# A change to a kernel

A Trainium2 kernel in Tile. Each change is traced through the code before it is run; then its result is given, and at the end why.

## The inputs

From the reference program:

~~~python
D_MODEL = 1024
BATCH = 1
SEQ = 256
DEPTH = 2
HEAD_DIM = 64
MOBA_HEADS = 8
SB_HEADS = 8
MOBA_WIDTH = MOBA_HEADS * HEAD_DIM
SB_WIDTH = SB_HEADS * HEAD_DIM
ATTN_IN = 3 * (MOBA_WIDTH + SB_WIDTH)
ATTN_OUT = MOBA_WIDTH + SB_WIDTH
MOBA_BLOCK = 256
MOBA_TOPK = 3
MOBA_Q_CHUNK = 32
SB_Q_BLOCK = 128
ROPE_THETA = 500000.0
ROPE_DIMS = HEAD_DIM // 4
GDN_HEADS = 8
GDN_HEAD_DIM = 128
GDN_WIDTH = GDN_HEADS * GDN_HEAD_DIM
GDN_IN = 4 * GDN_WIDTH + 2 * GDN_HEADS
GDN_CONV = 4
GDN_CHUNK = 64
FFN_HIDDEN = -(-8 * D_MODEL // (3 * 256)) * 256
N_EVEN = (DEPTH + 1) // 2
N_ODD = DEPTH // 2
EPS = 1e-6
CTX_LEN = 256
GRID_W = 64
D_FF = 2816
N_MOD = 9
D_MIX = 1024
F_GROUPS = 4
F_GROUP_DIM = 64
F_W = F_GROUPS * F_GROUP_DIM
CONV_HEADS = 4
CONV_HEAD_DIM = 64
CONV_W = CONV_HEADS * CONV_HEAD_DIM
CONV_K = 3
MLA_HEADS = 8
QK_NOPE = 64
QK_ROPE = 32
V_DIM = 64
Q_LORA = 384
KV_LORA = 256
MLA_OUT = MLA_HEADS * V_DIM
ROPE_BASE = 10000.0
AXIS_ROPE = QK_ROPE // 2
Q_BLOCK = 128
def setup_inputs(seed=0):
    out = dict(first_inputs(seed))
    for name, value in second_inputs(seed + 1).items():
        if name != "x":
            out[name + "_2"] = value
    return out
def setup_inputs(seed=0):
    import zlib
    import numpy as np
    out = dict(_drawn_inputs(seed))
    spreads = {}
    factors = {'norm_mix_g': 2.749,
     'gdn_norm_g': 4.95,
     'ctx_2': 3.817,
     'ffn1_norm_2': 8.0,
     'mix_norm_2': 5.676,
     'q_norm_2': 38.927,
     'kv_norm_2': 41.057,
     'ffn2_norm_2': 42.153,
     'final_norm_2': 8.129}
    for name, (base, spread) in spreads.items():
        noise = np.random.default_rng([zlib.crc32(name.encode()), seed]).standard_normal(out[name].shape)
        drawn = base * np.exp(spread * noise) if base else spread * noise
        out[name] = jnp.asarray(drawn.astype(out[name].dtype))
    for name, factor in factors.items():
        out[name] = (out[name] * factor).astype(out[name].dtype)
    return out
~~~

## The kernel

This version passes the check below. Parts that the changes do not touch are left out, as marked.

~~~python
import math
from contextlib import ExitStack
import numpy as np
import concourse.bass as bass
import concourse.tile as tile
from concourse import mybir
F32 = mybir.dt.float32
F32R = mybir.dt.float32r
I32 = mybir.dt.int32
AF = mybir.ActivationFunctionType
OP = mybir.AluOpType
AX = mybir.AxisListType
T = 256
D = 1024
KT = D // 128
FT = 2816 // 128
EPS = 1e-6
MODS_IN, MODS_OUT = 6, 10
THIRDS = [(0, 8), (8, 15), (15, 22)]
UNIT = 1024
NEG = -1.0e30
LOG_SET = "natural_log_exp_and_others"
SILU_SET = "silu_and_others"
ATTN_SCALE = 96.0 ** -0.5
def _mods(name, l, ch):
    return [("mod", (name, l, ch, kt), [(name, l, kt * 128, ch * 1024, 1024)]) for kt in range(KT)]
def _cols(key, name, l, c0, w=128, kts=KT):
    return ("mat", key, [(name, l, kt * 128, c0, w) for kt in range(kts)])
def _rows(key, name, l, m, k0, k1):
    return ("mat", key, [(name, l, k * 128, m * 128, 128) for k in range(k0, k1)])
def _spread(units, mods, every):
    out, mods = mods[:3], mods[3:]
    for i, u in enumerate(units):
        out.append(u)
        if i % every == every - 1 and mods:
            out.append(mods.pop(0))
    return out + mods
def _evenly(units, mods, a, b):
    n = len(units) - a - b
    out, k = [], 0
    for i, u in enumerate(units):
        out.append(u)
        while k < len(mods) and i >= a + k * n // len(mods):
            out.append(mods[k])
            k += 1
    return out
def _ffn_units(key, win, wout, l):
    u = []
    for t, (j0, j1) in enumerate(THIRDS):
        for j in range(j0, j1):
            u.append(_cols((key, "g", j), win, l, j * 128))
            u.append(_cols((key, "u", j), win, l, 2816 + j * 128))
        for m in range(KT):
            u.append(_rows((key, "o", t, m), wout, l, m, j0, j1))
    return u
# ... lines 56 to 69 left out
def plan():
    def A(l, *chs):
        return sum([_mods("ada_w", l, c) for c in chs], [])
    def B(l, *chs):
        return sum([_mods("w_mod_2", l, c) for c in chs], [])
# ... lines 75 to 98 left out
    u += _evenly(_ffn_units(("f", 1), "ffn_w_in", "ffn_w_out", 1), B(0, 1, 2), MODS_IN, MODS_OUT)
    u += _evenly(_ffn_units(("f1", 0), "ffn1_w_in_2", "ffn1_w_out_2", 0), B(0, 3, 4, 5, 6, 7), MODS_IN, MODS_OUT)
    u += _spread(_mix_units(0), B(0, 8), 2)
    u += _evenly(_ffn_units(("f2", 0), "ffn2_w_in_2", "ffn2_w_out_2", 0), B(1, 0, 1, 2, 3), MODS_IN, MODS_OUT)
    u += _evenly(_ffn_units(("f1", 1), "ffn1_w_in_2", "ffn1_w_out_2", 1), B(1, 4, 5, 6, 7), MODS_IN, MODS_OUT)
    u += _spread(_mix_units(1), B(1, 8), 2)
    u += _ffn_units(("f2", 1), "ffn2_w_in_2", "ffn2_w_out_2", 1)
    return u
PLAN = plan()
WIDTH = [sum(b[4] for b in x[2]) for x in PLAN]
OFFS = np.concatenate([[0], np.cumsum([w * 128 for w in WIDTH])]).tolist()
WTOTAL = OFFS[-1]
def pack_weights(inp):
# ... lines 112 to 117 left out
    arr["w_kr"] = np.tile(inp["w_in_2"][:, :, 1664:1696], (1, 1, 4))
# ... lines 119 to 128 left out
    for (kind, key, blocks), w, o in zip(PLAN, WIDTH, OFFS):
        v = out[o:o + 128 * w].reshape(128, w)
        c = 0
        for name, l, r0, c0, cw in blocks:
            a = arr[name] if l is None else arr[name][l]
            v[:, c:c + cw] = a[r0:r0 + 128, c0:c0 + cw]
            c += cw
    return out
def _vec(v):
    return np.ascontiguousarray(v.reshape(-1, 128).T)
COLS = {}
def _col_plan():
    o = 0
    for name, n in (("norm_mix_g", 16), ("norm_ffn_g", 16), ("ada_b", 96), ("final_norm_g", 8),
                    ("gdn_conv", 96), ("gdn_norm_g", 1), ("a_log", 1), ("dt", 1), ("c", 8),
                    ("b_mod_2", 144), ("ffn1_norm_2", 16), ("mix_norm_2", 16), ("ffn2_norm_2", 16),
                    ("final_norm_2", 8), ("conv_w_2", 12), ("q_norm_2", 6), ("kv_norm_2", 4),
                    ("c_2", 8), ("c_ctx_2", 8), ("inv_freq", 1)):
        COLS[name] = (o, n)
        o += n
    return o
NCOL = _col_plan()
def pack_cols(i):
    def pad(v):
        p = np.zeros((128, 1), np.float32)
        p[:v.size, 0] = v
        return p
    def lay(v):
        return np.concatenate([_vec(v[l]) for l in range(v.shape[0])], axis=1)
# ... lines 158 to 162 left out
    parts = {
        "norm_mix_g": lay(i["norm_mix_g"]), "norm_ffn_g": lay(i["norm_ffn_g"]), "ada_b": lay(i["ada_b"]),
        "final_norm_g": _vec(i["final_norm_g"]), "gdn_conv": conv1, "gdn_norm_g": _vec(i["gdn_norm_g"][0]),
        "a_log": pad(i["gdn_a_log"][0]), "dt": pad(i["gdn_dt_bias"][0]), "c": _vec(i["c"][0]),
        "b_mod_2": lay(i["b_mod_2"]), "ffn1_norm_2": lay(i["ffn1_norm_2"]), "mix_norm_2": lay(i["mix_norm_2"]),
        "ffn2_norm_2": lay(i["ffn2_norm_2"]), "final_norm_2": _vec(i["final_norm_2"]), "conv_w_2": conv2,
        "q_norm_2": lay(i["q_norm_2"]), "kv_norm_2": lay(i["kv_norm_2"]), "c_2": _vec(i["c_2"][0]),
# ... lines 170 to 172 left out
def constants():
# ... lines 174 to 188 left out
    st = np.where(p[:, None] < p[None, :], 0.0, NEG)
# ... lines 190 to 219 left out
    for g in range(2):
        s = slice(64 * g, 64 * g + 64)
        dd[s, 64 * g:64 * g + 64] = np.cos(ad) / 128.0
        dd[s, 128 + 64 * g:128 + 64 * g + 64] = np.sin(ad) / 128.0
# ... lines 224 to 229 left out
    c["rope2"] = np.concatenate([np.tile(np.cos(ang), (4, 1)), np.tile(np.sin(ang), (4, 1))], 1)
    return {k: np.ascontiguousarray(v.astype(np.float32)) for k, v in c.items()}
CONST = constants()
CONST_GROUPS = (("ident", "ones", "triu"),
# ... lines 234 to 236 left out
    def __init__(self, hi, lo):
        self.hi, self.lo = hi, lo
PHASES = {
    "attn": {"h": (512, 8), "qz": (512, 6), "v": (512, 4), "u": (256, 4), "og": (512, 8), "pz": (768, 3),
             "sm": (512, 2), "e": (768, 1), "pt": (768, 1), "tab": (512, 1), "t": (256, 2)},
    "ffn1": {"h": (512, 8), "t": (256, 4), "s": (256, 3), "hid": (512, 11), "macc": (1024, 2)},
    "ffn2": {"h": (512, 16), "t": (256, 4), "s": (512, 2), "hid": (512, 18), "macc": (1024, 2)},
    "gdn": {"h": (512, 8), "t": (256, 2), "qk": (512, 5), "v": (256, 5), "at": (384, 4), "lt": (384, 4),
            "vb": (256, 4), "dec": (384, 2), "kb": (256, 1), "m": (512, 2), "dt": (512, 3), "d": (512, 2),
            "y": (512, 2), "uu": (512, 2), "os": (512, 4), "ga": (256, 3)},
    "mix": {"h": (512, 18), "t": (256, 2), "raw": (512, 6), "tmp": (512, 4), "o": (512, 8), "p": (512, 2),
            "pt": (512, 2), "ru": (256, 1)},
}
LEAD = 2
TAIL = 3
class Builder:
    RAW, RAWM, SPL = 6, 3, 5
    LOOK, LOOKS = 12, 3
    def __init__(self, tc, es, a):
        self.tc, self.nc, self.a = tc, tc.nc, a
        def pool(name, bufs=1, **k):
            return es.enter_context(tc.tile_pool(name=name, bufs=bufs, **k))
        self.cp = pool("const")
        self.xp = pool("x")
        self.rp = pool("raw", self.RAW)
        self.rm = pool("rawm", self.RAWM)
        self.sp = pool("spl", self.SPL)
        self.np_ = pool("norm")
        self.sm = pool("small", 4)
        self.pp = pool("psum", space=bass.MemoryType.PSUM)
        self.pos = self.pd = self.ps = 0
        self.raw, self.spl = {}, {}
        self.mod = {}
        self.unsettled = None
        self.nt = 0
        self.pes = None
    def phase(self, name):
        if self.pes is not None:
            self.pes.close()
        self.pes = ExitStack()
        if name:
            self.tags = PHASES[name]
            self.wp = self.pes.enter_context(self.tc.tile_pool(name=name, bufs=1, reuse_waits="tile"))
    def t(self, tag, n=None, dt=F32):
        self.nt += 1
        c, b = self.tags[tag]
        return self.wp.tile([128, n or c], dt, name=f"{tag}_{self.nt}", tag=tag, bufs=b)
    def col(self, n):
        self.nt += 1
        return self.sm.tile([128, n], F32, name=f"s{self.nt}", tag="s")
    def keep(self, n, name):
        return self.cp.tile([128, n], F32, name=name)
    def nrm(self, tag, n, bufs):
        self.nt += 1
        return self.np_.tile([128, n], F32, name=f"{tag}_{self.nt}", tag=tag, bufs=bufs)
    def psum(self, tag, bufs):
        self.nt += 1
        return self.pp.tile([128, 512], F32, name=f"p{tag}_{self.nt}", tag=tag, bufs=bufs)
    def mm(self):
        return self.psum("mm", 3)
    def ax(self):
        return self.psum("ax", 3)
    def pump(self):
        nc = self.nc
        while self.pd < min(len(PLAN), self.pos + self.LOOK):
            kind, n, i = PLAN[self.pd][0], WIDTH[self.pd], self.pd
            p, tag = (self.rm, "rawm") if kind == "mod" else (self.rp, "raw")
            t = p.tile([128, UNIT], F32, name=f"r{i}", tag=tag)
            nc.sync.dma_start(t[:, :n], self.a["w"][OFFS[i]:OFFS[i] + 128 * n].rearrange("(p c) -> p c", p=128))
            self.raw[i] = t
            self.pd += 1
        ahead, i = 0, self.pos
        while i < self.pd and ahead < self.LOOKS:
            if PLAN[i][0] == "mat":
                ahead += 1
                if i >= self.ps:
                    n = WIDTH[i]
                    r = self.raw.pop(i)
                    h = self.sp.tile([128, UNIT], F32R, name=f"h{i}", tag="wh")
                    lo = self.sp.tile([128, UNIT], F32R, name=f"l{i}", tag="wl")
                    nc.scalar.copy(h[:, :n], r[:, :n])
                    nc.vector.tensor_tensor(lo[:, :n], r[:, :n], h[:, :n].bitcast(F32), op=OP.subtract)
                    self.spl[i] = Unit(h, lo)
                    self.ps = i + 1
            i += 1
    def get(self, key):
        self.flush()
        i = self.pos
        assert PLAN[i][1] == key, (PLAN[i][1], key)
        self.pump()
        self.pos += 1
        return self.spl.pop(i)
    def flush(self):
        while self.pos < len(PLAN) and PLAN[self.pos][0] == "mod":
            self.pump()
            r = self.raw.pop(self.pos)
            self.mod_unit(PLAN[self.pos][1], r)
            self.pos += 1
    def mm3(self, out, u, j, ah, al, start, stop, w=128):
        nc = self.nc
        wh, wl = u.hi[:, j * w:j * w + w], u.lo[:, j * w:j * w + w]
        nc.tensor.matmul(out, wh, ah, start=start, stop=False)
        nc.tensor.matmul(out, wh, al, start=False, stop=False)
        nc.tensor.matmul(out, wl, ah, start=False, stop=stop)
    def mmt(self, out, ah, al, u, j, start, stop, w=512):
        nc = self.nc
        wh, wl = u.hi[:, j * w:j * w + w], u.lo[:, j * w:j * w + w]
        nc.tensor.matmul(out, ah, wh, start=start, stop=False)
        nc.tensor.matmul(out, ah, wl, start=False, stop=False)
        nc.tensor.matmul(out, al, wh, start=False, stop=stop)
    def gemm(self, u, h, c0, c1, p=None):
        p = self.mm()[:, :c1 - c0] if p is None else p
        k = len(h)
        for j, (ah, al) in enumerate(h):
            self.mm3(p, u, j, ah[:, c0:c1], al[:, c0:c1], j == 0, j == k - 1)
        return p
    def lead(self, units, h, c0, c1):
        ps = [(self.ax if i % 2 else self.mm)()[:, :c1 - c0] for i in range(len(units))]
        k = len(h)
        for j, (ah, al) in enumerate(h):
            for u, p in zip(units, ps):
                self.mm3(p, u, j, ah[:, c0:c1], al[:, c0:c1], j == 0, j == k - 1)
        return ps
    def pair(self, tag, n):
        if n <= T:
            t = self.t(tag, 512, F32R)
            return t[:, :n], t[:, T:T + n]
        return self.t(tag, 512, F32R)[:, :n], self.t(tag, 512, F32R)[:, :n]
    def split(self, src, hi, lo):
        self.nc.scalar.copy(hi, src)
        self.nc.vector.tensor_tensor(lo, src, hi.bitcast(F32), op=OP.subtract)
        return hi, lo
    def log_set(self):
        self.tc.keep_in_program_order(self.nc.scalar.preload_act_table_set(LOG_SET))
    def mod_unit(self, key, r):
        self.settle()
        name, l, ch, kt = key
        s0, ns = (0, 1) if name == "ada_w" else (1, 2)
        if kt == 0:
            self.acc_mod = "macc" in self.tags
            if self.acc_mod:
                self.macc = [self.t("macc") for _ in range(ns)]
            else:
                self.pmod = self.psum("md", 1)
        if not self.acc_mod:
            self.mod_rows(self.pmod, self.cond[:, kt, :], r, kt == 0, kt == KT - 1)
            if kt == KT - 1:
                self.mod_end(key, self.pmod)
            return
        for s, a in enumerate(self.macc):
            e = self.mod_engine(s, kt)
            w = self.cond[:, kt, s0 + s:s0 + s + 1]
            if kt == 0:
                e.tensor_scalar(a, r, w, None, op0=OP.mult)
            else:
                e.scalar_tensor_tensor(a, r, w, a, op0=OP.mult, op1=OP.add)
        if kt == KT - 1:
            self.unsettled = key, s0, self.macc
    def mod_engine(self, s, kt):
        return self.nc.vector
    def mod_rows(self, p, w, r, start, stop):
        for g in range(4):
            self.nc.tensor.matmul(p[32 * g:32 * g + 32, :256], w, r[:, 256 * g:256 * g + 256],
                                  start=start, stop=stop)
    def settle(self):
        if self.unsettled is not None:
            key, s0, acc = self.unsettled
            self.unsettled = None
            p = self.psum("md", 1)
            for s, a in enumerate(acc):
                self.mod_rows(p, self.pick[:, s0 + s, :], a, s == 0, s == len(acc) - 1)
            self.mod_end(key, p)
    def mod_end(self, key, p):
        nc = self.nc
        name, l, ch, _ = key
        e = self.sm.tile([128, 256], F32, name=f"me{name}{l}{ch}", tag="me", bufs=1)
# ... lines 413 to 416 left out
        v = q[:, :256].rearrange("p (h g q) -> p g h q", h=2, g=4)
        ns = 1 if name == "ada_w" else 2
        t = self.keep(8 * ns, f"mod_{name}_{l}_{ch}")
        o, _ = COLS["ada_b" if ns == 1 else "b_mod_2"]
        nch = 6 if ns == 1 else 9
        b = self.cols[:, o + (l * nch + ch) * 8:o + (l * nch + ch) * 8 + 8]
        for s in range(ns):
            nc.vector.tensor_tensor(t[:, 8 * s:8 * s + 8].rearrange("p (g h) -> p g h", h=2),
                                    v[:, :, :, s if ns == 1 else 1 + s],
                                    b.rearrange("p (g h) -> p g h", h=2), op=OP.add)
            if ns == 2 and ch in (2, 8):
                nc.vector.tensor_scalar(t[:, 8 * s:8 * s + 8], t[:, 8 * s:8 * s + 8], 0.5, None, op0=OP.mult)
        self.mod[name, l, ch] = t
    def gain(self, name, l, gname, ch):
        t = self.mod[name, l, ch]
        o = COLS[gname][0] + 8 * l
        ns = 1 if name == "ada_w" else 2
        r = self.keep(8 * ns, f"gain_{name}_{l}_{ch}")
        for s in range(ns):
            self.nc.vector.scalar_tensor_tensor(r[:, 8 * s:8 * s + 8], t[:, 8 * s:8 * s + 8], 1.0,
                                                self.cols[:, o:o + 8], op0=OP.add, op1=OP.mult)
        return r
    def rsq(self, ss, inv):
        nc = self.nc
        r, y, a = self.nrm("r", T, 3), self.nrm("y", T, 2), self.nrm("a", T, 2)
        nc.scalar.activation(y, ss, AF.Ln, scale=inv, bias=self.eps)
        nc.scalar.activation(y, y, AF.Exp, scale=-0.5)
        nc.vector.tensor_tensor(a, y, y, op=OP.mult)
        nc.vector.scalar_tensor_tensor(a, ss, EPS / inv, a, op0=OP.add, op1=OP.mult)
        nc.vector.tensor_scalar(a, a, -0.5 * inv, 1.5, op0=OP.mult, op1=OP.add)
        nc.vector.tensor_tensor(r, y, a, op=OP.mult)
        return r
    def stats(self, total=KT):
        return {"acc": None, "first": {}, "n": {}, "total": total, "p": {}}
    def push(self, st, src, c0, c1):
        nc, tot = self.nc, st["total"]
        s = self.nrm("sq", 512, 2)
        c = slice(c0, c1)
        nc.scalar.activation(s[:, c], src[:, c], AF.Square)
        for g in range(c0 // T, c1 // T):
            n = st["n"][g] = st["n"].get(g, 0) + 1
            if n == 1:
                st["first"][g] = s
        if 1 < n < tot:
            if st["acc"] is None:
                st["acc"] = self.nrm("acc", 512, 1)
            a = st["acc"][:, c]
            e = nc.gpsimd if n < tot - 1 else nc.vector
            e.tensor_tensor(a, st["first"][c0 // T][:, c] if n == 2 else a, s[:, c], op=OP.add)
        if n == tot:
            for g in range(c0 // T, c1 // T):
                p = st["p"][g] = (self.ax() if g else self.psum("nm", 1))[:, :T]
                cg = slice(g * T, g * T + T)
                if tot > 1:
                    a = st["acc"] if tot > 2 else st["first"][g]
                    nc.tensor.matmul(p, self.ones, a[:, cg], start=True, stop=False)
                nc.tensor.matmul(p, self.ones, s[:, cg], start=tot == 1, stop=True)
    def enter(self, st, ns, A, B, lead):
        nc = self.nc
        h = [self.pair("h", ns * T) for _ in range(KT)]
        for s in range(ns):
            c = slice(s * T, s * T + T)
            r = self.rsq(st["p"][s], 1.0 / D)
            for k in range(KT):
                t = self.t("t")
                a, b = A[:, 8 * s + k:8 * s + k + 1], B[:, 8 * s + k:8 * s + k + 1]
                nc.vector.scalar_tensor_tensor(t, self.x[k][:, c], a, r, op0=OP.mult, op1=OP.mult)
                nc.scalar.activation(h[k][0][:, c], t, AF.Identity, bias=b)
                nc.vector.scalar_tensor_tensor(h[k][1][:, c], t, b, h[k][0][:, c].bitcast(F32),
                                               op0=OP.add, op1=OP.subtract)
            lead(h, s)
        return h
    def resid(self, m, p, c0, c1, gate):
        for s in range(c0 // T, c1 // T):
            v = self.x[m][:, s * T:s * T + T]
            self.nc.vector.scalar_tensor_tensor(v, p[:, s * T - c0:s * T + T - c0],
                                                gate[:, 8 * s + m:8 * s + m + 1], v, op0=OP.mult, op1=OP.add)
    def project_out(self, units, src, ns, gate, st, tail=True):
        n = ns * T
        lead = KT - TAIL if ns > 1 and tail else KT
        for m in range(lead):
            p = self.gemm(self.get(units(m)), src, 0, n)
            self.resid(m, p, 0, n, gate())
            if st is not None:
                self.push(st, self.x[m], 0, n)
        if lead < KT:
            us = [self.get(units(m)) for m in range(lead, KT)]
            for s in range(ns):
                for m in range(lead, KT):
                    p = self.gemm(us[m - lead], src, s * T, s * T + T)
                    self.resid(m, p, s * T, s * T + T, gate())
                    self.push(st, self.x[m], s * T, s * T + T)
    def ffn(self, key, st, ns, A, B, gate, more):
        nc = self.nc
        n = ns * T
        hid, us = {}, {}
        def act(j, pg, pu, c0, c1):
            s = self.t("s", n if ns > 1 else T)
            nc.scalar.activation(s[:, :c1 - c0], pg, AF.Silu)
            nc.vector.tensor_tensor(s[:, :c1 - c0], s[:, :c1 - c0], pu, op=OP.mult)
            if j not in hid:
                hid[j] = self.pair("hid", n)
            self.split(s[:, :c1 - c0], hid[j][0][:, c0:c1], hid[j][1][:, c0:c1])
        def lead(h, s):
            if s == 0:
                for j in range(LEAD):
                    us[j] = (self.get((key, "g", j)), self.get((key, "u", j)))
            ps = self.lead([u for j in range(LEAD) for u in us[j]], h, s * T, s * T + T)
            for j in range(LEAD):
                pg, pu = ps[2 * j:2 * j + 2]
                c = (s * T, s * T + T)
                act(j, pg, pu, *c)
        h = self.enter(st, ns, A, B, lead)
        new = self.stats() if more else None
        for t, (j0, j1) in enumerate(THIRDS):
            for j in range(max(j0, LEAD), j1):
                pg = self.gemm(self.get((key, "g", j)), h, 0, n)
                pu = self.gemm(self.get((key, "u", j)), h, 0, n)
                act(j, pg, pu, 0, n)
            if t == 2:
                self.log_set()
            self.project_out(lambda m: (key, "o", t, m), [hid[j] for j in range(j0, j1)], ns, gate,
                             new if t == 2 else None, tail=t == 2)
        return new
    def rope_tables(self):
        nc = self.nc
        pi = self.sm.tile([128, T], I32, name="pos_i", tag="me", bufs=1)
        nc.scalar.dma_start(pi, bass.AP(tensor=self.a["pos"].tensor, offset=self.a["pos"].offset,
                                        ap=[[0, 128], [1, T]]))
        ang, kk, rr = self.t("u"), self.t("u"), self.t("u")
        nc.vector.tensor_copy(kk, pi)
        o = COLS["inv_freq"][0]
        nc.vector.tensor_scalar(ang, kk, self.cols[:, o:o + 1], None, op0=OP.mult)
        tab = self.t("tab")
        magic = 12582912.0
        c1, c2 = 6.28125, 0.0019350051879882812
        c3 = 2 * math.pi - c1 - c2
        for i, (sh, add) in enumerate(((0.25, math.pi / 2), (0.0, 0.0))):
            nc.vector.tensor_scalar(kk, ang, 1 / (2 * math.pi), sh, op0=OP.mult, op1=OP.add)
            nc.vector.tensor_scalar(kk, kk, magic, None, op0=OP.add)
            nc.vector.tensor_scalar(kk, kk, magic, None, op0=OP.subtract)
            nc.vector.scalar_tensor_tensor(rr, kk, -c1, ang, op0=OP.mult, op1=OP.add)
            nc.vector.scalar_tensor_tensor(rr, kk, -c2, rr, op0=OP.mult, op1=OP.add)
            nc.vector.scalar_tensor_tensor(rr, kk, -c3, rr, op0=OP.mult, op1=OP.add)
            if add:
                nc.vector.tensor_scalar(rr, rr, add, None, op0=OP.add)
            nc.vector.tensor_scalar(rr, rr, math.pi, -math.pi, op0=OP.min, op1=OP.max)
            nc.scalar.activation(tab[:, i * T:i * T + T], rr, AF.Sin)
        return tab[:, :T], tab[:, T:]
    def vproj(self, key, h):
        ps = [self.mm(), self.mm()]
        for g in range(4):
            u = self.get((key, g))
            for i in range(2):
                kt = 2 * g + i
                ah, al = h[kt]
                for tt in range(2):
                    s = slice(128 * tt, 128 * tt + 128)
                    self.mmt(ps[tt], ah[:, s], al[:, s], u, i, kt == 0, kt == KT - 1)
        out = []
        for tt in range(2):
# ... lines 578 to 581 left out
    def headsplit(self, src):
        z = self.t("qz")
        self.nc.scalar.activation(z[:, :T], src, AF.Copy, scale=self.c["half"][:, 0:1])
        self.nc.vector.tensor_scalar(z[:, T:], src, self.c["half"][:, 1:2], None, op0=OP.mult)
        return z
    def av(self, pt, v, hp):
        nc = self.nc
        o = self.ax()
        for a in range(2):
            r = o[64 * a:64 * a + 64, :]
            h = slice((2 * hp + a) * 64, (2 * hp + a) * 64 + 64)
            nc.tensor.matmul(r[:, 0:128], v[0][:, h], pt[:, a, 0:128], start=True, stop=True)
            nc.tensor.matmul(r[:, 128:256], v[0][:, h], pt[:, a, 128:256], start=True, stop=False)
            nc.tensor.matmul(r[:, 128:256], v[1][:, h], pt[:, a, 256:384], start=False, stop=True)
        return self.split(o[:, :T], *self.pair("og", T))
    def moba_proj(self, h):
        nc = self.nc
        cos, sin = self.rope
        qz, ks = [], []
        for m in range(4):
            pq = self.gemm(self.get(("qa", m)), h, 0, T)
            pk = self.gemm(self.get(("ka", m)), h, 0, T)
            for p, i in ((pq, 0), (pk, 1)):
# ... lines 605 to 610 left out
                if i:
                    kk = self.x[m][:, T:]
                    nc.vector.tensor_tensor(kk, t, u, op=OP.add)
                    ks.append(kk)
                else:
                    nc.vector.tensor_tensor(t, t, u, op=OP.add)
                    qz.append(self.headsplit(t))
        return qz, ks, self.vproj("va", h)
    def softmax_rows(self, s, na, scale, P):
        nc = self.nc
        mx, tot = self.col(na), self.col(na)
        nc.vector.tensor_reduce(mx, s, axis=AX.X, op=OP.max)
        nc.vector.tensor_scalar(mx, mx, -scale, None, op0=OP.mult)
        for a in range(na):
            nc.scalar.activation(P[:, a], s[:, a], AF.Exp, scale=scale, bias=mx[:, a:a + 1],
                                 accum_out=tot[:, a:a + 1])
        nc.vector.reciprocal(tot, tot)
        for a in range(na):
            nc.vector.tensor_scalar(P[:, a], P[:, a], tot[:, a:a + 1], None, op0=OP.mult)
    def moba_scores(self, qkv, hp):
        nc = self.nc
        qz, ks, v = qkv
        P = self.t("pz").rearrange("p (a k) -> p a k", a=2)
        for qt in range(2):
            n = 128 * (qt + 1)
            s = self.mm().rearrange("p (a k) -> p a k", a=2)[:, :, :n]
            for a in range(2):
                q0 = a * T + qt * 128
                nc.tensor.matmul(s[:, a], qz[hp][:, q0:q0 + 128], ks[hp][:, :n], start=True, stop=True)
            sm = self.t("sm").rearrange("p (a k) -> p a k", a=2)[:, :, :n]
            mask = self.c["m_causal"][:, T - n:]
            nc.vector.tensor_tensor(sm, s, mask[:, None, :].to_broadcast([128, 2, n]), op=OP.add)
            self.softmax_rows(sm, 2, 0.125, P[:, :, 128 * qt:128 * qt + n])
        return P
    def moba_values(self, qkv, hp, P):
        nc = self.nc
        pt = self.t("pt").rearrange("p (a k) -> p a k", a=2)
        for a in range(2):
            p = self.ax()
            for i in range(3):
                nc.tensor.transpose(p[:, i * 128:i * 128 + 128], P[:, a, i * 128:i * 128 + 128], self.ident)
            (nc.scalar.copy if a else nc.vector.tensor_copy)(pt[:, a], p[:, :384])
        return self.av(pt, qkv[2], hp)
    def sb_proj(self, h):
        nc = self.nc
        qz, ks = [], []
        for m in range(4):
            pq = self.gemm(self.get(("qb", m)), h, 0, T)
            pk = self.gemm(self.get(("kb", m)), h, 0, T)
            qz.append(self.headsplit(pq))
            kk = self.x[4 + m][:, T:]
            nc.scalar.copy(kk, pk)
            ks.append(kk)
        return qz, ks, self.vproj("vb", h)
    def sb_scores(self, qkv, hp):
# ... lines 666 to 668 left out
        for a in range(2):
# ... lines 670 to 672 left out
            nc.tensor.matmul(s[:, 256:384], ks[hp][:, 128:256], qz[hp][:, o + 128:o + 256], start=True, stop=True)
            nc.vector.scalar_tensor_tensor(z[:, a], s[:, :384], 0.125, self.c["m_sb"], op0=OP.mult, op1=OP.add)
        nc.scalar.activation(e, z, AF.Abs)
        nc.scalar.activation(e, e, AF.Exp, scale=-1.0)
        nc.scalar.activation(e, e, AF.Ln, bias=1.0)
        nc.vector.scalar_tensor_tensor(e, z, 0.0, e, op0=OP.max, op1=OP.add)
        return z, e
    def sb_weights(self, z, e):
        nc = self.nc
        tl = self.c["tril"]
        for a in range(2):
            c = self.ax()
            nc.tensor.matmul(c[:, 0:128], tl, e[:, a, 0:128], start=True, stop=True)
            nc.tensor.matmul(c[:, 128:256], tl, e[:, a, 128:256], start=True, stop=False)
            nc.tensor.matmul(c[:, 128:256], self.ones, e[:, a, 256:384], start=False, stop=True)
            nc.tensor.matmul(c[:, 256:384], tl, e[:, a, 256:384], start=True, stop=True)
            nc.vector.tensor_tensor(z[:, a], z[:, a], c[:, :384], op=OP.subtract)
        nc.scalar.activation(z, z, AF.Exp)
    def attention(self, st, A, B, gate):
        h = self.enter(st, 1, A, B, lambda h, s: None)
        qa = self.moba_proj(h)
        P, oa, ob, ze = {}, [], [], {}
# ... lines 695 to 700 left out
        for i in range(6):
# ... lines 702 to 705 left out
            if i > 1:
                ob.append(self.av(ze[i - 2][0], qb[2], i - 2))
        new = self.stats()
        for s, o in ((0, oa), (1, ob)):
            for m in range(0, 8, 2):
                u = self.get(("ao", s, m))
                for i in range(2):
                    p = self.mm()[:, :T]
                    for j in range(4):
                        self.mm3(p, u, 4 * i + j, o[j][0], o[j][1], j == 0, j == 3)
                    self.resid(m + i, p, 0, T, gate())
                    if s:
                        self.push(new, self.x[m + i], 0, T)
# ... lines 719 to 749 left out
    def conv4(self, y, p, i):
        nc = self.nc
        o = COLS["gdn_conv"][0] + 4 * i
        w = [self.cols[:, o + j:o + j + 1] for j in range(4)]
        nc.vector.tensor_scalar(y, p, w[3], None, op0=OP.mult)
        for sft in (1, 2, 3):
            nc.vector.scalar_tensor_tensor(y[:, sft:], p[:, :T - sft], w[3 - sft], y[:, sft:],
                                           op0=OP.mult, op1=OP.add)
# ... lines 758 to 776 left out
    def bcol(self, i):
        return self.gb[:, i:i + 1].to_broadcast([128, 128])
# ... lines 779 to 781 left out
        at, lt = self.t("at"), self.t("lt")
# ... lines 783 to 814 left out
    def gdn_inverse(self, lts):
        nc = self.nc
        lev = self.c["m_lev"]
        def masked(n, pair):
            m = self.t("m")
            mv = m.rearrange("p (h b t) -> p h b t", h=2, b=2)
            for a in range(2):
                nc.gpsimd.tensor_tensor(mv[:, a], pair[a].rearrange("p (b t) -> p b t", b=3)[:, 0::2, :],
                                        lev[:, None, n * 128:n * 128 + 128].to_broadcast([128, 2, 128]), op=OP.mult)
            return m
        def tr(src):
            p = self.ax()
            for i in range(4):
                nc.tensor.transpose(p[:, i * 128:i * 128 + 128], src[:, i * 128:i * 128 + 128], self.ident)
            t = self.t("d")
            nc.scalar.copy(t, p)
            return t
        def prod(a, b):
            p = self.ax()
            for i in range(4):
                s = slice(i * 128, i * 128 + 128)
                nc.tensor.matmul(p[:, s], a[:, s], b[:, s], start=True, stop=True)
            return p
        G = range(len(lts))
# ... lines 839 to 862 left out
    def gdn_chain(self, heads, qkv):
        nc = self.nc
        mats = [self.gdn_mats(hd, *t) for hd, t in zip(heads, qkv)]
        G = range(len(heads) // 2)
# ... lines 867 to 907 left out
        return out
    def gdn(self, st, A, B, gate):
        nc = self.nc
        h = self.enter(st, 1, A, B, lambda h, s: None)
# ... lines 912 to 920 left out
        new = self.stats()
# ... lines 922 to 933 left out
    def mix(self, l, st, A, B, gate, ns):
        nc, c = self.nc, self.c
        no = T * ns
        raw, us = {}, {}
        first = (("kv", l, 0), ("kv", l, 1), ("kr", l), ("ql", l, 0))
        def put(key, p, c0, c1):
            if key not in raw:
                raw[key] = self.t("raw")
            nc.scalar.copy(raw[key][:, c0:c1], p)
        def lead(h, s):
            if s == 0:
                for key in first:
                    us[key] = self.get(key)
            for key in first:
                if key[0] != "ql" or s < ns:
                    cc = (s * T, s * T + T)
                    put(key, self.gemm(us[key], h, *cc), *cc)
        def normed(tiles, gname, cols):
            o = COLS[gname][0] + len(tiles) * l
            for s in range(cols // T):
                cc = slice(s * T, s * T + T)
                st = self.stats(len(tiles))
                for t in tiles:
                    self.push(st, t, s * T, s * T + T)
                r = self.rsq(st["p"][s], 1.0 / (128 * len(tiles)))
                for j, t in enumerate(tiles):
                    nc.vector.scalar_tensor_tensor(t[:, cc], t[:, cc], self.cols[:, o + j:o + j + 1], r,
                                                   op0=OP.mult, op1=OP.mult)
# ... lines 962 to 970 left out
        o = self.fourier(l, h, ns) + self.conv(l, h, ns)
        kv = [self.split(t, *self.pair("h", 512)) for t in kv]
        u = self.get(("uv", l))
        V = []
        for tt in range(4):
            ps = self.mm()
            s = slice(128 * tt, 128 * tt + 128)
            for kt in range(2):
                self.mmt(ps, kv[kt][0][:, s], kv[kt][1][:, s], u, kt, kt == 0, kt == 1)
# ... lines 980 to 982 left out
        K = []
        for p in range(4):
# ... lines 985 to 992 left out
            K += [a, b]
        ql = [self.split(t[:, :no], *self.pair("h", no)) for t in ql]
        for p in range(4):
            u = self.get(("uq", l, p))
            Q = []
            for i in range(2):
# ... lines 999 to 1002 left out
                nc.scalar.copy(q[:, :no], ps[:, :no])
                self.rope2(q, slice(64, 96) if i == 0 else slice(0, 32))
                Q.append(q)
            out = self.t("o")
            for s in range(ns):
                self.attend(Q, K[2 * p:2 * p + 2], V, p, s * T, 512 if s == 0 else 256, out)
            o.append(out)
        src = [self.split(t[:, :no], *self.pair("h", no)) for t in o]
        new = self.stats()
        self.project_out(lambda m: ("mo", l, m), src, ns, gate, new)
        return new
    def fourier(self, l, h, ns):
        nc, c = self.nc, self.c
        no = T * ns
        us, out = [], []
        for j in range(2):
            p = self.gemm(self.get(("f", l, j)), h, 0, no)
            t = self.t("tmp")
            nc.scalar.copy(t[:, :no], p)
            us.append(t)
            out.append(self.t("o"))
        for s in range(ns):
            P = []
            for nt in range(2):
                ps = self.ax()
                for j in range(2):
                    a = s * T + nt * 128
                    nc.tensor.matmul(ps[:, 256 * j:256 * j + 256], us[j][:, a:a + 128], c["dft_d"],
                                     start=True, stop=True)
                P.append(self.t("tmp"))
                nc.scalar.copy(P[nt], ps)
            for j in range(2):
                ps = self.ax()
                for i in range(4):
                    nt, cs = divmod(i, 2)
                    nc.tensor.matmul(ps[:, :T], P[nt][:, 256 * j + 128 * cs:256 * j + 128 * cs + 128],
                                     c["dft_n"][:, 512 * nt + 256 * cs:512 * nt + 256 * cs + 256],
                                     start=i == 0, stop=i == 3)
                nc.vector.tensor_copy(out[j][:, s * T:s * T + T], ps[:, :T])
        return out
    def conv(self, l, h, ns):
# ... lines 1044 to 1050 left out
        for j in range(2):
# ... lines 1052 to 1059 left out
            nc.vector.scalar_tensor_tensor(yv[:, :, 1:], gv[:, :, :T - 1], w[0], yv[:, :, 1:],
                                           op0=OP.mult, op1=OP.add)
            nc.vector.scalar_tensor_tensor(yv[:, :, :T - 1], gv[:, :, 1:], w[2], yv[:, :, :T - 1],
                                           op0=OP.mult, op1=OP.add)
            out.append(y)
        for j in range(2):
# ... lines 1066 to 1068 left out
    def rope2(self, t, rows):
        nc = self.nc
        ps = self.ax()
        nc.tensor.matmul(ps[:, :T], self.c["rot2"], t[:, :T], start=True, stop=True)
        u = self.t("ru")
        tab = self.c["rope2"]
        nc.vector.tensor_tensor(u[rows], ps[rows, :T], tab[rows, T:], op=OP.mult)
        nc.vector.tensor_tensor(t[rows, :T], t[rows, :T], tab[rows, :T], op=OP.mult)
        nc.vector.tensor_tensor(t[rows, :T], t[rows, :T], u[rows], op=OP.add)
    def attend(self, Q, K, V, hp, t0, nk, out):
        nc = self.nc
# ... lines 1080 to 1082 left out
        for a in range(2):
            hd = slice(64 * (2 * hp + a), 64 * (2 * hp + a) + 64)
            for qt in range(2):
                q = slice(t0 + 128 * qt, t0 + 128 * qt + 128)
                s = self.mm()
                nc.tensor.matmul(s[:, :nk], Q[a][:, q], K[a][:, k0:], start=True, stop=True)
                P = self.t("p")
# ... lines 1090 to 1099 left out
    def load_consts(self, i, tag):
        names = CONST_GROUPS[i]
        n = sum(CONST[x].shape[1] for x in names)
        t = self.cp.tile([128, n], F32, name=f"const{i}", tag=tag)
        self.nc.scalar.dma_start(t, self.a[f"const{i}"])
        o, c = 0, {}
        for x in names:
            c[x] = t[:, o:o + CONST[x].shape[1]]
            o += CONST[x].shape[1]
        return c
    def scaled(self, st, gname):
        r = self.rsq(st["p"][0], 1.0 / D)
        o = COLS[gname][0]
        for k in range(KT):
            v = self.x[k][:, :T]
            self.nc.vector.scalar_tensor_tensor(v, v, self.cols[:, o + k:o + k + 1], r, op0=OP.mult, op1=OP.mult)
            yield k, v
    def build(self):
        nc, a = self.nc, self.a
        self.cols = self.keep(NCOL, "cols")
        nc.scalar.dma_start(self.cols, a["cols"])
        self.x = []
        for k in range(KT):
            t = self.xp.tile([128, 512], F32, name=f"x{k}")
            nc.scalar.dma_start(t[:, :T], a["xT"][:, k])
            self.x.append(t)
        g0 = self.load_consts(0, "cst0")
        self.ident, self.ones, self.triu = g0["ident"], g0["ones"], g0["triu"]
        self.c = self.load_consts(1, "cst1")
        self.eps = self.keep(1, "eps")
        nc.vector.memset(self.eps, EPS)
        cond = self.cp.tile([128, KT, 32], F32, name="cond")
        self.cond = cond
        nc.gpsimd.memset(cond, 0.0)
        self.pick = self.cp.tile([128, 3, 32], F32, name="pick")
        nc.gpsimd.memset(self.pick, 0.0)
        for i, n in enumerate(("c", "c_2", "c_ctx_2")):
            nc.gpsimd.memset(self.pick[:, i, i:i + 1], 1.0)
            o = COLS[n][0]
            nc.scalar.activation(cond[:, :, i], self.cols[:, o:o + 8], AF.Silu)
        self.phase("attn")
        self.rope = self.rope_tables()
        self.log_set()
        st = self.stats()
        for k in range(KT):
            self.push(st, self.x[k], 0, T)
        def mods(name, l, i, gname):
            self.flush()
            self.settle()
            return self.gain(name, l, gname, i + 1), self.mod[name, l, i], lambda: self.mod[name, l, i + 2]
        for l in range(2):
            if l:
                self.phase("gdn")
            A, B, gate = mods("ada_w", l, 0, "norm_mix_g")
            st = (self.gdn if l else self.attention)(st, A, B, gate)
            self.dump(f"x{2 * l}")
            self.phase("ffn1")
            A, B, gate = mods("ada_w", l, 3, "norm_ffn_g")
            st = self.ffn(("f", l), st, 1, A, B, gate, True)
            self.dump(f"x{2 * l + 1}")
        new = self.stats()
        for k in range(KT):
            nc.scalar.dma_start(self.x[k][:, T:], a["ctxT"][:, k])
            self.push(new, self.x[k], T, 512)
        for k, v in self.scaled(st, "final_norm_g"):
            self.push(new, self.x[k], 0, T)
        self.dump("x3")
        self.c = self.load_consts(2, "cst1")
        st = new
        w = "w_mod_2"
        for l in range(2):
            last = l == 1
            self.phase("ffn2")
            A, B, gate = mods(w, l, 0, "ffn1_norm_2")
            st = self.ffn(("f1", l), st, 2, A, B, gate, True)
            self.dump(f"y{l}a")
            self.phase("mix")
            A, B, gate = mods(w, l, 3, "mix_norm_2")
            st = self.mix(l, st, A, B, gate, 1 if last else 2)
            self.dump(f"y{l}b")
            self.phase("ffn1" if last else "ffn2")
            A, B, gate = mods(w, l, 6, "ffn2_norm_2")
            st = self.ffn(("f2", l), st, 1 if last else 2, A, B, gate, True)
            self.dump(f"y{l}c")
        for k, v in self.scaled(st, "final_norm_2"):
            (nc.sync if k % 2 else nc.scalar).dma_start(a["out"][:, k], v)
        self.phase(None)
        assert self.pos == len(PLAN)
    def dump(self, name):
        pass
def body(tc, a):
    with ExitStack() as es:
        Builder(tc, es, a).build()
def arrays(inputs):
    inp = {k: np.asarray(v) for k, v in inputs.items()}
    r = {"w": pack_weights(inp), "cols": pack_cols(inp), "pos": np.ascontiguousarray(inp["positions"]).reshape(1, T)}
    for n, k in (("xT", "x"), ("ctxT", "ctx_2")):
        r[n] = np.ascontiguousarray(inp[k][0].T.reshape(KT, 128, T).transpose(1, 0, 2))
    for i, names in enumerate(CONST_GROUPS):
        r[f"const{i}"] = np.ascontiguousarray(np.concatenate([CONST[x] for x in names], axis=1))
    return r
def kernel(**inputs):
    import concourse.bacc as _bacc
    import concourse.tile as _tile
    from concourse import mybir as _mybir
    from concourse.bass_utils import run_bass_kernel_spmd as _run
    nc = _bacc.Bacc("TRN2", target_bir_lowering=False, num_devices=1)
    data = arrays(inputs)
    a = {}
    for name, v in data.items():
        a[name] = nc.dram_tensor(name, v.shape, _mybir.dt.from_np(v.dtype), kind="ExternalInput").ap()
    a["out"] = nc.dram_tensor("out", (128, KT, T), F32, kind="ExternalOutput").ap()
# ... lines 1212 to 1217 left out
~~~

## The check

Each version is built for the chip and then run in the instruction-level simulator with its race detector on. The run must end, and the outputs must be finite and agree with the reference within bounds. A version can fail by a data race, a semaphore race, a deadlock, NaN or inf, wrong values, a read of memory that it has not written, or a refusal by the build. The simulator fills memory that was never written with NaN and refuses most reads of bytes that still belong to an earlier tile. Tile gives a tile its slot at its first write; tiles of one tag take their slots in the order in which the code first writes them, while other ready work may be reordered; a deadlock over slots is found when the kernel is built.

## Change 1, to the kernel above

~~~diff
--- before.py
+++ after.py
@@ -270,6 +270,7 @@
         self.unsettled = None
         self.nt = 0
         self.pes = None
+        self.early = {}
     def phase(self, name):
         if self.pes is not None:
             self.pes.close()
@@ -277,21 +278,20 @@
         if name:
             self.tags = PHASES[name]
             self.wp = self.pes.enter_context(self.tc.tile_pool(name=name, bufs=1, reuse_waits="tile"))
+    def named(self, tag):
+        self.nt += 1
+        return f"{tag}_{self.nt}"
     def t(self, tag, n=None, dt=F32):
-        self.nt += 1
-        c, b = self.tags[tag]
-        return self.wp.tile([128, n or c], dt, name=f"{tag}_{self.nt}", tag=tag, bufs=b)
+        pool, (c, b) = (self.ep, self.early[tag]) if tag in self.early else (self.wp, self.tags[tag])
+        return pool.tile([128, n or c], dt, name=self.named(tag), tag=tag, bufs=b)
     def col(self, n):
-        self.nt += 1
-        return self.sm.tile([128, n], F32, name=f"s{self.nt}", tag="s")
+        return self.sm.tile([128, n], F32, name=self.named("s"), tag="s")
     def keep(self, n, name):
         return self.cp.tile([128, n], F32, name=name)
     def nrm(self, tag, n, bufs):
-        self.nt += 1
-        return self.np_.tile([128, n], F32, name=f"{tag}_{self.nt}", tag=tag, bufs=bufs)
+        return self.np_.tile([128, n], F32, name=self.named(tag), tag=tag, bufs=bufs)
     def psum(self, tag, bufs):
-        self.nt += 1
-        return self.pp.tile([128, 512], F32, name=f"p{tag}_{self.nt}", tag=tag, bufs=bufs)
+        return self.pp.tile([128, 512], F32, name=self.named("p" + tag), tag=tag, bufs=bufs)
     def mm(self):
         return self.psum("mm", 3)
     def ax(self):
@@ -471,21 +471,25 @@
                     a = st["acc"] if tot > 2 else st["first"][g]
                     nc.tensor.matmul(p, self.ones, a[:, cg], start=True, stop=False)
                 nc.tensor.matmul(p, self.ones, s[:, cg], start=tot == 1, stop=True)
-    def enter(self, st, ns, A, B, lead):
-        nc = self.nc
-        h = [self.pair("h", ns * T) for _ in range(KT)]
-        for s in range(ns):
-            c = slice(s * T, s * T + T)
-            r = self.rsq(st["p"][s], 1.0 / D)
-            for k in range(KT):
-                t = self.t("t")
-                a, b = A[:, 8 * s + k:8 * s + k + 1], B[:, 8 * s + k:8 * s + k + 1]
-                nc.vector.scalar_tensor_tensor(t, self.x[k][:, c], a, r, op0=OP.mult, op1=OP.mult)
-                nc.scalar.activation(h[k][0][:, c], t, AF.Identity, bias=b)
-                nc.vector.scalar_tensor_tensor(h[k][1][:, c], t, b, h[k][0][:, c].bitcast(F32),
-                                               op0=OP.add, op1=OP.subtract)
+    def enter(self, st, ns, A, B, lead, early=None):
+        h = early or [self.pair("h", ns * T) for _ in range(KT)]
+        if early:
+            lead(h, 1)
+        for s in range(1 if early else ns):
+            self.enter_stream(st, s, A, B, h)
             lead(h, s)
         return h
+    def enter_stream(self, st, s, A, B, h):
+        nc = self.nc
+        c = slice(s * T, s * T + T)
+        r = self.rsq(st["p"][s], 1.0 / D)
+        for k in range(KT):
+            t = self.t("t")
+            a, b = A[:, 8 * s + k:8 * s + k + 1], B[:, 8 * s + k:8 * s + k + 1]
+            nc.vector.scalar_tensor_tensor(t, self.x[k][:, c], a, r, op0=OP.mult, op1=OP.mult)
+            nc.scalar.activation(h[k][0][:, c], t, AF.Identity, bias=b)
+            nc.vector.scalar_tensor_tensor(h[k][1][:, c], t, b, h[k][0][:, c].bitcast(F32),
+                                           op0=OP.add, op1=OP.subtract)
     def resid(self, m, p, c0, c1, gate):
         for s in range(c0 // T, c1 // T):
             v = self.x[m][:, s * T:s * T + T]
@@ -506,7 +510,7 @@
                     p = self.gemm(us[m - lead], src, s * T, s * T + T)
                     self.resid(m, p, s * T, s * T + T, gate())
                     self.push(st, self.x[m], s * T, s * T + T)
-    def ffn(self, key, st, ns, A, B, gate, more):
+    def ffn(self, key, st, ns, A, B, gate, more, early=None, before_last=None):
         nc = self.nc
         n = ns * T
         hid, us = {}, {}
@@ -518,7 +522,7 @@
                 hid[j] = self.pair("hid", n)
             self.split(s[:, :c1 - c0], hid[j][0][:, c0:c1], hid[j][1][:, c0:c1])
         def lead(h, s):
-            if s == 0:
+            if not us:
                 for j in range(LEAD):
                     us[j] = (self.get((key, "g", j)), self.get((key, "u", j)))
             ps = self.lead([u for j in range(LEAD) for u in us[j]], h, s * T, s * T + T)
@@ -526,7 +530,7 @@
                 pg, pu = ps[2 * j:2 * j + 2]
                 c = (s * T, s * T + T)
                 act(j, pg, pu, *c)
-        h = self.enter(st, ns, A, B, lead)
+        h = self.enter(st, ns, A, B, lead, early)
         new = self.stats() if more else None
         for t, (j0, j1) in enumerate(THIRDS):
             for j in range(max(j0, LEAD), j1):
@@ -535,6 +539,8 @@
                 act(j, pg, pu, 0, n)
             if t == 2:
                 self.log_set()
+                if before_last:
+                    before_last()
             self.project_out(lambda m: (key, "o", t, m), [hid[j] for j in range(j0, j1)], ns, gate,
                              new if t == 2 else None, tail=t == 2)
         return new
@@ -1147,6 +1153,17 @@
             self.flush()
             self.settle()
             return self.gain(name, l, gname, i + 1), self.mod[name, l, i], lambda: self.mod[name, l, i + 2]
+        first = {}
+        def context():
+            new = self.stats()
+            for k in range(KT):
+                nc.scalar.dma_start(self.x[k][:, T:], a["ctxT"][:, k])
+                self.push(new, self.x[k], T, 512)
+            self.early = {"h": (512, 16)}
+            h = first["h"] = [self.pair("h", 512) for _ in range(KT)]
+            self.early = {}
+            first["mods"] = self.gain("w_mod_2", 0, "ffn1_norm_2", 1), self.mod["w_mod_2", 0, 0]
+            self.enter_stream(new, 1, *first["mods"], h)
         for l in range(2):
             if l:
                 self.phase("gdn")
@@ -1154,13 +1171,13 @@
             st = (self.gdn if l else self.attention)(st, A, B, gate)
             self.dump(f"x{2 * l}")
             self.phase("ffn1")
+            es2 = ExitStack()
+            if l:
+                self.ep = es2.enter_context(self.tc.tile_pool(name="early", bufs=1, side="right", reuse_waits="tile"))
             A, B, gate = mods("ada_w", l, 3, "norm_ffn_g")
-            st = self.ffn(("f", l), st, 1, A, B, gate, True)
+            st = self.ffn(("f", l), st, 1, A, B, gate, True, before_last=context if l else None)
             self.dump(f"x{2 * l + 1}")
         new = self.stats()
-        for k in range(KT):
-            nc.scalar.dma_start(self.x[k][:, T:], a["ctxT"][:, k])
-            self.push(new, self.x[k], T, 512)
         for k, v in self.scaled(st, "final_norm_g"):
             self.push(new, self.x[k], 0, T)
         self.dump("x3")
@@ -1169,9 +1186,16 @@
         w = "w_mod_2"
         for l in range(2):
             last = l == 1
-            self.phase("ffn2")
-            A, B, gate = mods(w, l, 0, "ffn1_norm_2")
-            st = self.ffn(("f1", l), st, 2, A, B, gate, True)
+            if l:
+                self.phase("ffn2")
+                A, B, gate = mods(w, l, 0, "ffn1_norm_2")
+                st = self.ffn(("f1", l), st, 2, A, B, gate, True)
+            else:
+                self.phase("ffn2")
+                self.flush()
+                self.settle()
+                st = self.ffn(("f1", 0), st, 2, *first["mods"], lambda: self.mod[w, 0, 2], True, early=first["h"])
+                es2.close()
             self.dump(f"y{l}a")
             self.phase("mix")
             A, B, gate = mods(w, l, 3, "mix_norm_2")
~~~

### Trace

1. The hunks, in order.
- `__init__`: adds `self.early = {}`.
- `named`, `t`, `col`, `nrm`, `psum`: naming is factored out; `t` uses pool `self.ep` for a tag in `self.early`.
- `enter`: split into `enter` and `enter_stream`; with `early`, `lead(h, 1)` comes first and only stream 0 is entered.
- `ffn`: gains `early` and `before_last`; `lead` fetches units `if not us`; `before_last()` runs before the last `project_out`.
- `context()`: ctx DMA into `x[k][:, T:]`, pushes (tags `sq`, `acc`, PSUM `ax`), 16 `h` tiles in `early`, `gain`, `enter_stream` (tags `r`, `y`, `a`, `t`).
- `build`: pool `early` opens on the right side after `phase("ffn1")` at l = 1 and closes after `ffn(("f1", 0))`; the old ctx loop is removed.

2. Names. `col` now yields `s_N` and `t("s")` also yields `s_N`. Can they collide? Each call of `named` raises `self.nt`, so every N is used once and the names stay distinct.

3. Does `self.mod["w_mod_2", 0, 1]` exist when `context()` runs? The plan line is `_evenly(_ffn_units(("f", 1), ...), B(0, 1, 2), 6, 10)`. `def B(l, *chs)` makes this l = 0, channels 1 and 2: 16 mod units.
The ffn units: third 0 has 16 + 8 (indices 0..23), third 1 has 14 + 8 (24..45), third 2 has g/u at 46..59 and `o` at 60..67. Total 68, so n = 68 - 16 = 52.
Mod k follows unit i = 6 + k*52//16: k = 0 gives 6, k = 7 gives 28, k = 8 gives 32, k = 15 gives 54.
Channel 1 ends at k = 7 and is left `unsettled`; `mod_unit` for k = 8 opens with `self.settle()`, which writes `self.mod[name, l, ch] = t`. That happens at the `get` of unit 33, well before `context()` after unit 59. The key exists.

4. `self.mod["w_mod_2", 0, 0]`. No printed plan line carries channel 0 of layer 0; it sits in the left-out lines 75 to 98, ahead of the ffn-1 units. If its last unit were left `unsettled`, the `settle` that `mods("ada_w", l, 3, "norm_ffn_g")` calls before the ffn settles it. The read in `context()` comes after.

5. Channel 2 ends at k = 15 and stays `unsettled`, holding two `macc` tiles of the `ffn1` pool. `context()` calls neither `flush` nor `settle`, and it needs no gate. The new branch runs `self.phase("ffn2")`, `self.flush()`, `self.settle()`, the same sequence that `mods` expands to, minus `gain`. The gate lambda reads `self.mod[w, 0, 2]` only in `project_out`, after that `settle`.

6. The moved DMA into `x[k][:, T:]`. Earlier users of those bytes are the attention keys `ks`, long finished in program order. The ffn at ns = 1 has `resid` on `x[m][:, 0:256]` only. The DMA and the `Square` in `push` share the tile `x[k]`, and Tile orders them by tile access. Any use of these columns inside `gdn` is in left-out lines and precedes this point.

7. Tags `sq` (2 slots) and `acc` (1 slot). `context()` has its own `new`, g = 1: push 1 keeps `first[1]`; push 2 allocates `acc` and writes `acc[:, 256:512]` from `first`; pushes 3..7 add; push 8 issues both matmuls into `self.ax()`. All readers of this `acc` precede the ffn's own pushes, which begin in the following `project_out`. The `ffn` stats object is created earlier but allocates no `acc` until its push 2. No two `acc` tiles are live together.

8. The later `new` in `build` now holds stream 0 only. Push 2 has `st["acc"] is None`, allocates, and writes `[:, 0:256]`; push 8 reads `a[:, cg]` with g = 0. `enter` loops `range(1)` and reads only `st["p"][0]`, so the missing `p[1]` is never looked up.

9. PSUM `ax` (3 slots). The context statistic `p[1]` is read by `rsq` inside `context()` and released there. In `lead(h, 1)`, four outputs go mm, ax, mm, ax: two of each tag's three slots, read by `act`. The `nm` tile from the `scaled` pushes stays live until `enter_stream(st, 0, ...)`, which is now traced after `lead(h, 1)`; nothing in `lead` allocates `nm`. `r` has 3 slots and each is read out within its own loop. No slot cycle forms.

10. The `h` tiles. `pair("h", 512)` has n > T and takes two tiles; 8 pairs make 16, equal to `bufs` 16, all live at once. `self.early` only ever holds the tag `h` and is reset before `enter_stream`; `t("t")` comes from `ffn1` (4 slots, 256 wide). Columns 256:512 are written in `context()`; `lead(h, 1)` reads exactly those. Columns 0:256 are written by `enter_stream(st, 0, ...)` before `lead(h, 0)` and before the full-width gemms.

11. `hid` and unit order. `lead(h, 1)` finds `us` empty and gets g0, u0, g1, u1, the plan's order. `act` creates `hid[0]`, `hid[1]` and writes columns 256:512; `lead(h, 0)` fills 0:256 before `project_out` reads 0:512. Four `wh`/`wl` units are held across both leads out of `SPL` = 5. At the `get` of u1, `pump` splits up to g2 (fifth slot) and u2 (sixth), which needs g0 released after `lead(h, 0)`. The slot is given at the first write, other ready work may be reordered, and no `wh` tile written later is needed by either lead, so the wait resolves.

12. Values. `A[:, 8 + k]` and `B[:, 8 + k]` are the s = 1 halves, written by `gain` and `mod_end` with ns = 2. The context stream in `x[k][:, T:]` is untouched between `context()` and the `resid` of `("f1", 0)`, so the normalised input is the same. `Ln` and `Exp` follow `log_set()`.

13. Space, per partition, in KiB. Persistent printed pools: x 16, raw 24, rawm 12, spl 40, norm 13 (r 3, y 2, a 2, sq 4, acc 2): 105, plus constants that are left out.
- `ffn1`: h 16, t 4, s 3, hid 22, macc 8 = 53; with `early` 32 it is 85.
- `ffn2`: h 32, t 4, s 4, hid 36, macc 8 = 84. In the new `("f1", 0)` phase `t("h")` is never called on `self.wp`, so 52 + 32 = 84.
- `mix` as declared: h 36, t 2, raw 12, tmp 8, o 16, p 4, pt 4, ru 1 = 83. `attn`: 16 + 12 + 8 + 4 + 16 + 9 + 4 + 3 + 3 + 2 + 2 = 79.
The new peak is 85, one KiB above the 84 of the passing version: 190 of about 208 usable, as the Trainium skill's page "SBUF — State Buffer" gives the limit. That leaves 18 KiB for constants, `cols` (about 2), `cond` 1, `me` 1 and mod tiles. The constants' widths are left out, so the total cannot be formed.

14. Pool lifetimes. `early` opens inside `ffn1`, outlives it, and closes before `ffn2` does. It is placed with `side="right"`, apart from the phase pools, and is the only pool there. The Trainium skill does not say how such a pool is checked. All its readers are traced before `es2.close()`.

15. Weighing. No printed line gives a race, a stale read, a missing key or a slot cycle. The riskiest new access is `lead(h, 1)` reading the early `h` tiles before stream 0 is written; `ah[:, c0:c1]` with c0 = 256 keeps it on the columns `context()` wrote. The open risk is a refusal for space, from the 1 KiB rise or the right-side pool. The forecast is a pass.

Verdict before the run: it passes the check (chance of passing: 66 in 100).

### Result

The version passed the check.

## Why change 1 passed

A near version deadlocked:

~~~text
DeadlockException: Deadlock detected!
Tile acc_1038_9782 (needed by I-9783, InstTensorTensor from kernel.py::469) is waiting for a slot of tag 'acc' of pool 'norm' (bufs=1); all of that tag's slots are held by acc_999_9632.
Tile sq_1040_9813 (needed by I-9814, InstActivation from kernel.py::459) is waiting for a slot of tag 'sq' of pool 'norm' (bufs=2); all of that tag's slots are held by sq_1035_9749, sq_1037_9780.
Tile h342_10065 (needed by I-10067, InstTensorCopy from kernel.py::321) is waiting for a slot of tag 'wh' of pool 'spl' (bufs=5); all of that tag's slots are held by h337_9914, h338_9946, h339_10047, h340_10053, h341_10059.
[cut]
~~~

From that version to this one:

~~~diff
--- before.py
+++ after.py
@@ -279,22 +279,18 @@
             self.tags = PHASES[name]
             self.wp = self.pes.enter_context(self.tc.tile_pool(name=name, bufs=1, reuse_waits="tile"))
+    def named(self, tag):
+        self.nt += 1
+        return f"{tag}_{self.nt}"
     def t(self, tag, n=None, dt=F32):
-        self.nt += 1
-        if tag in self.early:
-            c, b = self.early[tag]
-            return self.ep.tile([128, n or c], dt, name=f"{tag}_{self.nt}", tag=tag, bufs=b)
-        c, b = self.tags[tag]
-        return self.wp.tile([128, n or c], dt, name=f"{tag}_{self.nt}", tag=tag, bufs=b)
+        pool, (c, b) = (self.ep, self.early[tag]) if tag in self.early else (self.wp, self.tags[tag])
+        return pool.tile([128, n or c], dt, name=self.named(tag), tag=tag, bufs=b)
     def col(self, n):
-        self.nt += 1
-        return self.sm.tile([128, n], F32, name=f"s{self.nt}", tag="s")
+        return self.sm.tile([128, n], F32, name=self.named("s"), tag="s")
     def keep(self, n, name):
         return self.cp.tile([128, n], F32, name=name)
     def nrm(self, tag, n, bufs):
-        self.nt += 1
-        return self.np_.tile([128, n], F32, name=f"{tag}_{self.nt}", tag=tag, bufs=bufs)
+        return self.np_.tile([128, n], F32, name=self.named(tag), tag=tag, bufs=bufs)
     def psum(self, tag, bufs):
-        self.nt += 1
-        return self.pp.tile([128, 512], F32, name=f"p{tag}_{self.nt}", tag=tag, bufs=bufs)
+        return self.pp.tile([128, 512], F32, name=self.named("p" + tag), tag=tag, bufs=bufs)
     def mm(self):
         return self.psum("mm", 3)
@@ -1160,5 +1156,5 @@
         first = {}
         def context():
-            new = first["st"] = self.stats()
+            new = self.stats()
             for k in range(KT):
                 nc.scalar.dma_start(self.x[k][:, T:], a["ctxT"][:, k])
@@ -1182,5 +1178,5 @@
             st = self.ffn(("f", l), st, 1, A, B, gate, True, before_last=context if l else None)
             self.dump(f"x{2 * l + 1}")
-        new = first["st"]
+        new = self.stats()
         for k, v in self.scaled(st, "final_norm_g"):
             self.push(new, self.x[k], 0, T)
~~~

The tightest place is tag `acc`, allocated in `push` by `self.nrm("acc", 512, 1)`: one slot, one tile per stats object, held until its last reader. Three stats objects now follow each other: that of `context()`, the ffn's `new` in the last `project_out`, and the one fed by `self.scaled(st, "final_norm_g")`. The rule comes from the code and the message: a tile of a one-slot tag cannot be written until the previous tile is released.

In the near version `new = first["st"]` reuses the context's object. Its `st["acc"]` is not None, so the `scaled` pushes write and read the same tile again, and it stays held across the ffn's pushes. Those need a second `acc` at their push 2, and `scaled` needs their result `st["p"][0]`. This is the cycle in the message: `acc_1038_9782` (I-9783) waits on `acc_999_9632`, the ffn's tile and the context's tile, as the `self.nt` count shows: after the context's `acc` at 999 come six `sq`, one `ax`, 16 `h`, `r`, `y`, `a` and eight `t` (1000 to 1033), then the ffn's `mm` 1034, `sq` 1035, `mm` 1036, `sq` 1037 and `acc` 1038. `sq_1040_9813` waits because `sq_1035_9749` and `sq_1037_9780` are the inputs of that blocked add; `h342_10065` is likely downstream.

`new = self.stats()` after the loop gives the `scaled` pushes their own `acc`, so the context's tile ends at its push 8 matmul. Before the change one object served both streams safely, since the ctx pushes came after the ffn. The pass settles nothing about the chip.

The trace in hindsight. The forecast was right. Steps 7 and 8 decided it: the context's `acc` is read out inside `context()`, and the later `new` allocates its own. Step 15 ranked the early `h` read and space as the main risks rather than this slot.

Step 13 is false in its peak: it leaves out the `gdn` phase, whose tags as declared in `PHASES` sum to 86 KiB (h 16, t 2, qk 10, v 5, at 6, lt 6, vb 4, dec 3, kb 1, m 4, dt 6, d 4, y 4, uu 4, os 8, ga 3). By that count the 85 KiB of `ffn1` with `early` is not a new peak, and the 1 KiB rise that step 15 repeats does not exist. The conclusions of the other steps hold.

Step 4 rested on left-out plan lines for `self.mod["w_mod_2", 0, 0]`, step 6 on left-out `gdn` lines, step 13 on unprinted constant widths, and step 14 on unknown handling of `side="right"`. The result settles these for the build and simulator: the key exists, the 85 KiB of `ffn1` with `early` fits, the pool is accepted, and the `wh` wait of step 11 resolves.

To carry over. When part of an accumulation is moved earlier across another user of a one-slot tag, check whether the moved part's tile has any later write or read; if that later use depends on the intervening user's result, the build finds a slot deadlock.
